# A change to a kernel

A Trainium2 kernel in raw Bass. Each change is traced through the code before it is run; then its result is given, and at the end why.

## The inputs

From the reference program:

~~~python
D_MODEL = 1024
BATCH = 1
SEQ = 1024
DEPTH = 2
CHUNK = 64
N_EVEN = (DEPTH + 1) // 2
N_ODD = DEPTH // 2
RMS_EPS = 1e-6
L2_EPS = 1e-6
F32 = jnp.float32
BRANCH_WIDTH = D_MODEL // 2
MIX_WIDTH = 2 * BRANCH_WIDTH
GDN_HEAD_DIM = 128
GDN_HEADS = BRANCH_WIDTH // GDN_HEAD_DIM
GDN_CONV = 4
SWA_HEAD_DIM = 64
SWA_Q_HEADS = BRANCH_WIDTH // SWA_HEAD_DIM
SWA_KV_HEADS = SWA_Q_HEADS // 4
SWA_KV_WIDTH = SWA_KV_HEADS * SWA_HEAD_DIM
SWA_WINDOW = 128
SWA_WINDOW_CHUNKS = SWA_WINDOW // CHUNK
REL_BUCKETS = 32
REL_MAX_DIST = SWA_WINDOW
S5_GROUP = 16
S5_GROUPS = BRANCH_WIDTH // S5_GROUP
S5_STATE = 64
RWKV_HEAD_DIM = 64
RWKV_HEADS = BRANCH_WIDTH // RWKV_HEAD_DIM
RWKV_DECAY_LORA = 64
RWKV_A_LORA = 64
RWKV_GN_EPS = 64e-5
RWKV_SHIFT_WIDTH = 3 * BRANCH_WIDTH + RWKV_DECAY_LORA + RWKV_A_LORA
EVEN_SIZES = (3 * BRANCH_WIDTH, GDN_HEADS, GDN_HEADS, BRANCH_WIDTH, BRANCH_WIDTH, SWA_KV_WIDTH, SWA_KV_WIDTH, BRANCH_WIDTH)
EVEN_COLS = sum(EVEN_SIZES)
~~~

The reference program's inputs, by name, type and shape:

~~~text
x: float32 [1, 1024, 1024]
even_norm: float32 [1, 1024]
even_w_in: float32 [1, 1024, 3336]
gdn_conv_w: float32 [1, 4, 1536]
gdn_a_log: float32 [1, 4]
gdn_dt_bias: float32 [1, 4]
gdn_out_norm: float32 [1, 128]
swa_q_norm: float32 [1, 64]
swa_k_norm: float32 [1, 64]
swa_sinks: float32 [1, 8]
even_w_out: float32 [1, 1024, 1024]
rel_bias: float32 [32, 8]
odd_norm: float32 [1, 1024]
odd_w_in: float32 [1, 1024, 3200]
s5_lambda_re: float32 [1, 32, 64]
s5_lambda_im: float32 [1, 32, 64]
s5_log_step: float32 [1, 32]
s5_b_re: float32 [1, 32, 64, 16]
s5_b_im: float32 [1, 32, 64, 16]
s5_c_re: float32 [1, 32, 16, 64]
s5_c_im: float32 [1, 32, 16, 64]
s5_d: float32 [1, 512]
s5_w_glu: float32 [1, 512, 1024]
rwkv_mu: float32 [1, 1664]
rwkv_w0: float32 [1, 512]
rwkv_w2: float32 [1, 64, 512]
rwkv_a0: float32 [1, 512]
rwkv_a2: float32 [1, 64, 512]
rwkv_k_k: float32 [1, 512]
rwkv_k_a: float32 [1, 512]
rwkv_r_k: float32 [1, 8, 64]
rwkv_ln_w: float32 [1, 512]
rwkv_ln_b: float32 [1, 512]
odd_w_out: float32 [1, 1024, 1024]
~~~

## The kernel

This version passes the check below. Parts that the changes do not touch are left out, as marked.

~~~python
from contextlib import ExitStack
import math
import numpy as np
import concourse.bass as bass
from concourse import mybir
F32 = mybir.dt.float32
F32R = mybir.dt.float32r
I32 = mybir.dt.int32
ALU = mybir.AluOpType
ACT = mybir.ActivationFunctionType
AX = mybir.AxisListType.X
D, T, P = 1024, 1024, 128
KT = D // P
NT = T // P
# ... lines 15 to 48 left out
    half, exact = 16, 8
# ... lines 50 to 58 left out
    for at, n, scale, eps in ((0, 8, 1, 64 * RMS_EPS), (8, 2, 1 / 64, RMS_EPS), (10, 4, 128, 128 * L2_EPS), (14, 4, 1, L2_EPS)):
# ... lines 60 to 78 left out
        self.ps = ctx.enter_context(nc.psum_tensor("banks", [P, 8, 512], F32))
    def sem(self, name, kept=False):
# ... lines 81 to 103 left out
    def at(self, col, shape, rows=(0, P)):
        n = int(np.prod(shape))
        (lo, area), = [(lo, area) for lo, hi, area in self.areas if lo <= col and col + n <= hi]
        v = area[rows[0]:rows[1], col - lo:col - lo + n]
        if len(shape) == 1:
            return v
        names = "abcd"[:len(shape)]
        return v.rearrange(f"p ({' '.join(names)}) -> p {' '.join(names)}", **{x: s for x, s in zip(names[1:], shape[1:])})
# ... lines 112 to 115 left out
A_BIG = 4224
A_F = [20608 + 4096 * i for i in range(7)]
A_T = 49280
GDN_INVERT = dict(blocks=A_F[3], lanes=A_F[3] + 1024, scratch=A_F[3] + 2048, corner=A_T + 3100)
R7_INVERT = [dict(blocks=blocks, scratch=A_F[6] + 1024, lanes=A_F[4] + 3072, corner=A_F[4] + 2048) for blocks in (A_F[6], A_F[4] + 1024)]
# ... lines 121 to 135 left out
def norm_transpose(co, tag, src, ahead, gained, gain=None, first=None, kept=None, stored=()):
# ... lines 137 to 148 left out
    summed, rooted, inverted, scaled, turned, gained_x, high, low_pool, low_dve, one_hot = (
        co.sem(f"{tag}_{x}") for x in ("summed", "rooted", "inverted", "scaled", "turned", "gained_x", "high", "low_pool", "low_dve", "one_hot"))
    sems = loaded + [summed, rooted, inverted, scaled, turned, gained_x, high, low_pool, low_dve, one_hot]
# ... lines 152 to 261 left out
    return dict(sync=sync, scalar=scalar, vector=vector, gpsimd=gpsimd, tensor=tensor, half_ready=half_ready, constants=constants, sems=sems)
def weight_slot(co, n):
    return co.at(A_F[5] + 1024 * (n % 3), (KT, P))
def project_ahead(co, tag, w, blocks, small=None):
    co.weights_in = [co.sem(f"{tag}_w{i}") for i in range(3)]
    co.small_in = co.sem(f"{tag}_small_in")
    co.w_split = [co.sem(f"{tag}_w_{x}") for x in ("high", "low")]
    co.projecting = co.weights_in + [co.small_in] + co.w_split
# ... lines 270 to 319 left out
def project(co, tag, w, blocks, conv_w=None, small=None, mu=None, also=None, beside=None, glu=None, norm=None):
# ... lines 321 to 336 left out
    high, low = co.w_split
# ... lines 338 to 361 left out
    banks = lambda b: co.ps[:, b:b + 2, :]
    co.u_spilled, co.finished, co.small_out = spilled, finished, small_out
    co.convolved = convolved
# ... lines 365 to 583 left out
def swa_norms(co, queries, key, gains, loads, later):
# ... lines 585 to 589 left out
    rows = co.at(A_T + 2048, (Q,))
    high, low = co.row_parts
    scale, eps = (co.at(A_CST + C_PARAM + i, (1,)) for i in range(2))
    pairs = co.pairs_r
    own_quarter = co.at(A_CST + C_QUARTER, (4,))
    quarters = [(slice(R * q, R * q + R), slice(Q * q, Q * q + Q)) for q in range(4)]
    paired, squared, summed, rooted, inverted, high_r, low_r, spread, normed, key_in, value_in, gates_in, other_in, expanded, q_squared, q_summed, q_kept = (co.sem(f"eq_{x}") for x in (
# ... lines 597 to 680 left out
    return dict(sync=sync, scalar=scalar, tensor=tensor, vector=vector, q_squared=(q_squared, HG), q_kept=(q_kept, 1), key_normed=(normed, 1), all_normed=(normed, N), value_in=(value_in, 16), gates_in=(gates_in, 16 * len(loads[2:])),
                expanded=(expanded, 1))
# ... lines 683 to 685 left out
    rows = slice(32 * b, 32 * b + 32)
    return nc.scalar.activation(dst[rows, first:first + 4, :], store[rows, first:first + 4, 32 * b:32 * b + 32], ACT.Copy)
def invert(co, tag, store, at, first_bank=0, four=False, pace=lambda t: t, paces={}, ready=None, free=None, second=37, zz_made=None):
# ... lines 689 to 696 left out
    half = [slice(0, 64), slice(64, 128)]
    bank = lambda rows, i, s: co.ps[rows, i, :].rearrange("p (m s) -> p m s", s=s)
    pair = [(first_bank + 2 * h * four, first_bank + 2 * h * four + 1) for h in range(2)]
    of_group = lambda g: first_bank + g % (4 if four else 2)
    cleared, chain, x_ready, v_ready, zeroed, x_placed, v_placed, y_made, y_out, z_made, x10_out, z_out, yy_made, yy_out, zz_out = (
        co.sem(f"{tag}_{x}") for x in ("cleared", "chain", "x_ready", "v_ready", "zeroed", "x_placed", "v_placed", "y_made", "y_out", "z_made",
                                       "x10_out", "z_out", "yy_made", "yy_out", "zz_out"))
    zz_made = zz_made or co.sem(f"{tag}_zz_made")
# ... lines 705 to 853 left out
    return dict(gpsimd=gpsimd, vector=vector, scalar=scalar, tensor=tensor, finished=finished, made=((zz_made, 4), (zz_out, 4)))
# ... lines 855 to 874 left out
def gdn_front(co, a_log, dt_bias):
# ... lines 876 to 891 left out
    rows = co.at(A_F[3] + 3072, (Q,))
    high, low = (co.rounded(f"k_rows_{n}", A_F[3] + 1024 * i, (T,)) for i, n in enumerate(("hi", "lo")))
# ... lines 894 to 896 left out
    n_st = co.at(A_F[4], (N, P))
    blocks = co.at(GDN_INVERT["blocks"], (N, 32))
    decay, scored = ([co.at(A_F[3] + 1024 + 1024 * i + 512 * c, (HG, P)) for c in range(2)] for i in range(2))
    strict = co.at(A_CST + C_UT0 + P, (P,)).rearrange("p (o t) -> p o t", o=1).to_broadcast([P, HG, P])
    ident, upper = co.at(A_CST + C_ID, (P,)), co.at(A_CST + C_UT0, (P,))
    bank = lambda b: co.ps[:, b, :].rearrange("p (h t) -> p h t", h=HG)
    loaded, on_act, on_dve, on_pe, squared, summed, rooted, inverted, high_r, low_r, spread, normed, cumulated, products, decayed, n_made, clipped, sliced, rowed, headed, dch = (
        co.sem(f"gdf_{x}") for x in ("loaded", "on_act", "on_dve", "on_pe", "squared", "summed", "rooted", "inverted", "high_r", "low_r", "spread", "normed",
                                     "cumulated", "products", "decayed", "n_made", "clipped", "sliced", "rowed", "headed", "dch"))
    co.n_sliced, co.n_made = sliced, n_made
# ... lines 907 to 910 left out
    def scalar(act):
# ... lines 912 to 916 left out
        def slices(c):
# ... lines 918 to 1031 left out
        for i, rows_ in enumerate((comb_rows, co.gc_rows)):
# ... lines 1033 to 1053 left out
    return dict(sync=sync, scalar=scalar, tensor=tensor, vector=vector)
def gdn_state(co, expanded, q_squared):
# ... lines 1056 to 1059 left out
    n_st = co.at(A_F[4], (NT * HG, P))
    G = A_BIG + 2112
    qk_at, kt_at, bv_at = ([co.at(G + 1536 * i + 512 * j, (HG, P)) for i in range(2)] for j in range(3))
    decay, grow = ([co.at(G + 3072 + 1024 * j + 512 * i, (HG, P)) for i in range(2)] for j in range(2))
    VN, R, S = co.at(G + 5120, (HG, P)), co.at(A_BIG + 15552, (HG, P)), co.at(A_T + 3072, (HG, P))
    ident, upper = co.at(A_CST + C_ID, (P,)), co.at(A_CST + C_UT0, (P,))
    incl = upper.rearrange("p (o t) -> p o t", o=1).to_broadcast([P, HG, P])
    bank = lambda b: co.ps[:, b, :].rearrange("p (h t) -> p h t", h=HG)
# ... lines 1068 to 1071 left out
    zeroed, ks, resid, vn_made, vn_out, outs, o_out, updated = (
        co.sem(f"gds_{x}") for x in ("zeroed", "ks", "resid", "vn_made", "vn_out", "outs", "o_out", "updated"))
    pairs = lambda c: [(2 * c + pair, pair, (2 * pair, 2 * pair + 1)) for pair in range(2)]
# ... lines 1075 to 1201 left out
    return dict(gpsimd=gpsimd, tensor=tensor, vector=vector, scalar=scalar)
# ... lines 1203 to 1207 left out
    co.skew = nc.dram_tensor("bias_by_query", (heads, 64 * 192), F32, kind="Internal").ap()
# ... lines 1209 to 1233 left out
    return dict(sync=sync, tensor=tensor, vector=vector)
# ... lines 1235 to 1240 left out
def swa_attend(co, sinks, zb, ahead, norms, late):
# ... lines 1242 to 1247 left out
    C, NC = 2, T // 64
# ... lines 1249 to 1254 left out
    scored, added, maxed, inverted, powered, normed, turned, pt_out, mixed, gated, dch = (
        co.sem(f"swa_{x}") for x in ("scored", "added", "maxed", "inverted", "powered", "normed", "turned", "pt_out", "mixed", "gated", "dch"))
    banks = co.ps[:, 4:4 + C, :].rearrange("p c (h t) -> p (c h) t", h=WB)
# ... lines 1258 to 1396 left out
    return dict(sync=sync, gpsimd=gpsimd, tensor=tensor, vector=vector, scalar=scalar)
NORM_PACES = dict(scalar=(0, 0.5, 4, 7), tensor=(3, 8, 10, 11), vector=(1, 2, 5, 7))
FINISH_PACES = dict(scalar=(0, 0, 0.2, 2.7, 5, 7), tensor=(0.1, 0.11, 4.5, 7, 8, 9), vector=(0, 0, 0.7, 3, 6.6, 9.6))
def delta_norm(co, x, gain, gate):
# ... lines 1401 to 1404 left out
    high, low = (co.rounded(f"eo_rows_{n}", here + 2048 + 1024 * i, (T,)) for i, n in enumerate(("hi", "lo")))
    rows = co.at(here, (Q,))
    own_quarter = co.at(A_CST + C_QUARTER, (4,))
    quarters = [(slice(32 * q, 32 * q + 32), slice(Q * q, Q * q + Q)) for q in range(4)]
    squared, summed, joined, rooted, inverted, high_r, low_r, spread, gated = (
        co.sem(f"eo_{n}") for n in ("squared", "summed", "joined", "rooted", "inverted", "high_r", "low_r", "spread", "gated"))
    normed = co.sem("eo_normed")
# ... lines 1412 to 1417 left out
        nc.scalar.activation(rows, rows, ACT.Sqrt, bias=co.at(co.eps_at[HEAD * RMS_EPS * L2_EPS], (1,)), scale=1.0 / HEAD).then_inc(rooted, 1)
# ... lines 1419 to 1465 left out
    return dict(scalar=scalar, tensor=tensor, vector=vector), normed, (gated, N)
def project_out(co, tag, w, mixed, hi_at, lo_at, res, dst, stored, paces, ready, freed, w_at, rows, early, fetched=False, fetch={}, keep=None, split=(), slots=range(KT), after=None, begin=0, split_made=(), banks_free=None):
# ... lines 1468 to 1485 left out
    summed, squared, rooted, rated = (co.sem(f"{tag}_{x}") for x in ("summed", "squared", "rooted", "rated"))
# ... lines 1487 to 1586 left out
    return dict(sync=sync, scalar=scalar, tensor=tensor, vector=vector)
def start(co):
    nc = co.nc
    co.constants_in, co.identity_in, set_ = co.sem("constants"), co.sem("identity"), co.sem("epsilons")
    co.xt = [co.rounded(f"xt_{n}", A_BIG + 8192 * i, (KT, T)) for i, n in enumerate(("hi", "lo"))]
    co.w_parts = [[co.rounded(f"w_{n}{i}", A_F[5] + 3072 + 2048 * m + 1024 * i, (KT, P)) for i in range(2)] for m, n in enumerate(("hi", "lo"))]
    co.small_parts = co.rounded("wsmall_parts", A_EARLY, (KT, 16))
    co.chunk_r = co.rounded("one_chunk", A_MISC + 992, (NT,))
    co.gc_rows = co.rounded("gc_rows", A_MISC + 864, (P,))
    co.gc_by_head = co.rounded("gc_by_head", A_BIG + 7744, (HG, P))
    co.row_parts = [co.rounded(f"rows_{n}", A_T + 1024 * i, (T,)) for i, n in enumerate(("hi", "lo"))]
    co.row_parts_big = [co.rounded(f"rows_big_{n}", A_BIG + 1024 * i, (T,)) for i, n in enumerate(("hi", "lo"))]
    co.row_parts_out = [co.rounded(f"rows_out_{n}", A_F[6] + 1024 * i, (T,)) for i, n in enumerate(("hi", "lo"))]
    co.two_pairs_r = co.rounded("two_pairs", A_T + 3632, (2, P))
    co.hot_r = co.rounded("one_hot", A_MISC + 832, (32,))
    co.pairs_r = co.rounded("pairs", A_BIG + 13504, (5, P))
    co.q_squares = co.at(A_T + 3600, (T // 4,))
    co.eps_at = {RMS_EPS: A_MISC + 568, GN_EPS: A_MISC + 569, 128 * L2_EPS: A_MISC + 570, 64 * RMS_EPS: A_MISC + 571, HEAD * RMS_EPS * L2_EPS: A_MISC + 572}
# ... lines 1605 to 1609 left out
def even_layer(co, a, cst, x, dst, following):
# ... lines 1611 to 1617 left out
    zg = nc.dram_tensor("even_gates", (2 * WB, P, T), F32, kind="Internal").ap()
# ... lines 1619 to 1633 left out
    w_in = [co.sem(f"eout_w{k}", kept=True) for k in range(3)]
    w_ahead = [(co.at(A_F[3] + 1024 * k, (D,)), a["even_w_out"][0][W + k * P:W + (k + 1) * P, :], sem) for k, sem in enumerate(w_in)]
    cleared = clearing(co, at=-20)
    norms = swa_norms(co, qb, kb, (qn, kn), [(kb, kvb[0]), (vb, kvb[1])] + [(zb[b], zg[WB + b]) for b in range(WB)], [(za[b], zg[b]) for b in range(WB)])
    side_by_side(co, cleared, norms, swa_attend(co, a["swa_sinks"][0], co.at(A_F[6], (WB, T)), w_ahead, norms, 10), gdn_state(co, norms["expanded"], norms["q_squared"]))
    kept = [co.at(A_F[4 if t < 4 else 3] + 1024 * (t % 4), (D,)) for t in range(NT)]
    out_stored = [co.sem(f"eout_stored{i}", kept=True) for i in range(3)]
    cleared = clearing(co, at=100)
    normed, delta_normed, gated = delta_norm(co, v, on, za)
# ... lines 1643 to 1648 left out
    return dict(gained=gained, kept=kept, stored=[(out_stored[i], 16 * len(range(i, NT, 3))) for i in range(3)])
SG, SP, SCH, SC8 = 32, 64, 16, 8
NPAIR = SG // 2
# ... lines 1652 to 1673 left out
        half = [co.at(A_F[0] + 3840, (2, P)), co.at(A_F[4] + 3840, (2, P))]
        whole = co.at(A_EARLY, (4, P))
        self.before = [[whole[:, 0:2, :], whole[:, 2:4, :]], half]
# ... lines 1677 to 1695 left out
    co.s5_loaded, co.b_in, co.d_in = (co.sem(f"s5_{x}", kept=True) for x in ("loaded", "b_in", "d_in"))
# ... lines 1697 to 1710 left out
    co.c_in = co.sem("s5_c_in")
    return [(co.s5.cnat[i][:, :, d, :], a[f"s5_c_{name}"][0].rearrange("g c p -> (g c) p").rearrange("(n q) p -> q n p", q=P), co.c_in)
            for i, name in enumerate(("re", "im")) for d in range(2)]
def s5_beside(co, a, u5, y5, ahead):
# ... lines 1715 to 1720 left out
    co.r7_loads = 16 * len(ahead)
    (step_out, rates, grown, angles, turned_angles, c_turned, c_taken, bp_made, ck_made, bp_turned, bp_taken, zeroed, k_made, k_out, placed,
     fed, scanned, made, y_out, cubed, tanhed, gelu, high, low, dch, ahead_in) = (co.sem(f"s5_{x}") for x in (
         "step_out", "rates", "grown", "angles", "turned_angles", "c_turned", "c_taken", "bp_made", "ck_made", "bp_turned", "bp_taken",
         "zeroed", "k_made", "k_out", "placed", "fed", "scanned", "made", "y_out", "cubed", "tanhed", "gelu", "high", "low", "dch", "ahead_in"))
    gelu_in, u_in, y_stored = ([co.sem(f"s5_{x}{b}") for b in range(WB)] for x in ("gelu_in", "u_in", "y_stored"))
    co.r7_loaded = ahead_in
# ... lines 1728 to 1761 left out
    def scalar(act):
# ... lines 1763 to 1787 left out
        def store_y(b):
            us = s.us[b % 2].rearrange("p (m g) t -> p m g t", g=2)
            for g in range(2):
                act.wait_ge(made, 2 * b + g + 1)
                nc.scalar.activation(us[:, :, g, :], co.ps[:, 4 + g, :].rearrange("p (m t) -> p m t", m=4), ACT.Copy).then_inc(y_out, 1)
            act.wait_ge(y_out, 2 * b + 2)
# ... lines 1794 to 1798 left out
        def high_of(b):
            act.wait_ge(gelu, b + 1)
            nc.scalar.activation(s.y_high[b], s.y[b], ACT.Copy).then_inc(high, 1)
# ... lines 1802 to 1829 left out
    def tensor(pe):
# ... lines 1831 to 1843 left out
        def kernels(b):
# ... lines 1845 to 1849 left out
            if b >= 2:
                pe.wait_ge(y_out, 2 * (b - 1))
# ... lines 1852 to 1867 left out
        def outputs(b):
# ... lines 1869 to 1871 left out
            if b == WB - 1:
                pe.wait_ge(y_out, 2 * b)
# ... lines 1874 to 1877 left out
            for m in range(4):
                for i in range(2):
                    for g in range(2):
                        rows = slice(64 * g, 64 * g + 64)
                        last = nc.tensor.matmul(out(g, m), s.ck[i][rows, 4 * b + m, 1:9, :].rearrange("p k c -> p (k c)"), s.before[i][m // 2][rows, m % 2, :], start=False, stop=m == 3 and i == 1)
                        if m == 3 and i == 1:
                            last.then_inc(made, 1)
# ... lines 1885 to 1912 left out
    def vector(dve):
# ... lines 1914 to 1975 left out
        for at, powers in ((4, (1, 2, 4)), (5, (8, 16)), (6, (32,)), (7, (64,))):
# ... lines 1977 to 1981 left out
            for m in powers:
                pairs = NPAIR // 2 if m == 64 else NPAIR
# ... lines 1984 to 1989 left out
        def scan(b):
# ... lines 1991 to 2007 left out
            if b:
                dve.wait_ge(made, 2 * b)
# ... lines 2010 to 2029 left out
        def low_of(b):
            dve.wait_ge(high, b + 1)
            tt(s.y_low[b], s.y[b], s.y_high[b].bitcast(F32), ALU.subtract).then_inc(low, 1)
# ... lines 2033 to 2055 left out
    return dict(sync=sync, gpsimd=gpsimd, scalar=scalar, tensor=tensor, vector=vector), dict(x=(s.y_high, s.y_low), low=low)
LOGW = -math.exp(-0.5)
class R7:
    def __init__(self, co, half):
# ... lines 2060 to 2075 left out
        self.n_st = co.at(A_BIG + 4096 * half, (NT * 4, P))
        self.blocks = co.at(R7_INVERT[half]["blocks"], (NT * 4, 32))
# ... lines 2078 to 2088 left out
def clearing(co, at=-2, still=None, only=None):
# ... lines 2090 to 2095 left out
    return dict(gpsimd=gpsimd, old=old)
def reusing(co, cleared, at):
    nc = co.nc
    reusable = co.sem("reusable")
    old = cleared["old"]
    cleared["old"] = ()
    def gpsimd(pool):
        yield 4.5
        nc.gpsimd.memset(co.at(A_MISC + 584, (1,)), 0.0).then_inc(reusable, 1)
    def waiting(eng):
        yield at
        eng.wait_ge(reusable, 1)
    co.release(old)
# ... lines 2109 to 2126 stand in the diff
    (started, halved, made, v_placed, tanhed, rated, mixed, kk_raw, squared, summed, rooted, inverted, high_r, low_r, spread, normed, paired, centred, shifted,
     e0_out, e2_out, e1_out, formed, bonus, bout, b_rated, used, zeroed, pairs_made, kept, sliced, dch) = (co.sem(f"r7p{half}_{y}") for y in (
         "started", "halved", "made", "v_placed", "tanhed", "rated", "mixed", "kk_raw", "squared", "summed", "rooted", "inverted", "high_r", "low_r", "spread", "normed",
         "paired", "centred", "shifted", "e0_out", "e2_out", "e1_out", "formed", "bonus", "bout", "b_rated", "used", "zeroed", "pairs_made",
         "kept", "sliced", "dch"))
    startm = co.at(A_CST + C_START, (T,))
# ... lines 2133 to 2138 stand in the diff
    high, low = x.row_parts
    pairs = co.two_pairs_r
    scale, eps = (co.at(A_CST + C_PARAM + 4 + i, (1,)) for i in range(2))
    own_quarter = co.at(A_CST + C_QUARTER, (4,))
    quarters = [(slice(32 * q, 32 * q + 32), slice(Q * q, Q * q + Q)) for q in range(4)]
    strict = co.at(A_CST + C_M4 + P, (P,)).bitcast(I32)
    def tensor(pe):
        at = paces["tensor"]
        for j in range(2):
            yield at["gates"][j]
# ... lines 2149 to 2156 left out
            for h in range(2):
                for part in range(2):
                    rows_ = slice(64 * part, 64 * part + 64)
                    last = nc.tensor.matmul(banks(2 * j + part)[:, h, :], x.w2a2[rows_, cols], x.wa[rows_, h * 512:(h + 1) * 512], start=True, stop=True)
                    if h:
                        last.then_inc(made, 1)
        yield at["sums"]
        pe.wait_ge(tanhed, 2 if half else 3)
        for j in range(2):
            pe.wait_ge(squared, j + 1)
            for own, of in quarters:
                last = nc.tensor.matmul(banks(sums_at)[own, 0, 0:Q], co.at(A_CST + C_SUM2 + 31 - 2 * j, (32,)), sq[j][:, of], start=j == 0, stop=j == 1)
            last.then_inc(summed, 1)
        for j in range(2):
            yield at["bonus"][j]
# ... lines 2172 to 2175 left out
            for h in range(2):
                last = nc.tensor.matmul(banks(bonus_at[j])[:, h, :], x.rk1[j], x.late[j][:, h * 512:(h + 1) * 512], start=True, stop=True)
            last.then_inc(bonus, 1)
        yield at["spread"]
        pe.wait_ge(paired, 1)
        pe.wait_ge(low_r, 4)
        for j in range(2):
            if not half or j:
                pe.wait_ge(bout, j if half else j + 1)
            for h in range(2):
                hs = slice(512 * h, 512 * h + 512)
                nc.tensor.matmul(banks(spread_at[j])[:, h, :], pairs[:, j, :], low[:, hs], start=True, stop=False)
                last = nc.tensor.matmul(banks(spread_at[j])[:, h, :], pairs[:, j, :], high[:, hs], start=False, stop=True)
            last.then_inc(spread, 1)
        for c in range(NT):
            yield at["pairs"](c)
# ... lines 2192 to 2206 stand in the diff
        yield at["start"]
        if half:
            nc.scalar.activation(x.v[:, 1, :], x.v3_made, ACT.Copy).then_inc(v_placed, 1)
        else:
            act.wait_ge(co.convolved, 7)
            act.wait_ge(co.r7_loaded, co.r7_loads)
            nc.scalar.activation(x.wa[0:64, :], x.wa[0:64, :], ACT.Tanh).then_inc(started, 1)
        for j in range(2):
            yield at["gates"][j]
            for part, (out, bias) in enumerate(((x.lw[j], "w0"), (x.b[:, j, :], "a0"))):
                act.wait_ge(made, 2 * j + part + 1)
# ... lines 2218 to 2223 left out
            nc.scalar.activation(x.late[j], x.b[:, j, :], ACT.Identity, bias=c_("omka", j), scale=c_("k_a", j)).then_inc(mixed, 1)
            nc.scalar.activation(x.kk[:, j, :], x.k[:, j, :], ACT.Copy, scale=c_("k_k", j)).then_inc(kk_raw, 1)
            nc.scalar.activation(sq[j], x.k[:, j, :], ACT.Square, scale=c_("k_k", j)).then_inc(squared, 1)
        yield at["root"]
        act.wait_ge(summed, 2)
        nc.scalar.activation(rows, banks(sums_at)[:, 0, 0:Q], ACT.Sqrt, bias=eps, scale=scale).then_inc(rooted, 1)
        for j in range(2):
            if j:
                yield at["high"]
                act.wait_ge(inverted, 1)
                for q, (_, of) in enumerate(quarters):
                    nc.scalar.activation(high[:, of], rows, ACT.Copy, scale=own_quarter[:, q:q + 1]).then_inc(high_r, 1)
            yield at["decay"][j]
# ... lines 2237 to 2242 left out
            nc.scalar.activation(x.late[j], x.late[j], ACT.Exp).then_inc(e2_out, 1)
        for c0, c1 in ((0, 3), (3, 6), (6, 8)):
            yield at["slices"](c1)
            act.wait_ge(kept, c1)
            for b in range(4):
                own = slice(32 * b, 32 * b + 32)
                nc.scalar.activation(x.blocks[own, 4 * c0:4 * c1, :], x.n_st[own, 4 * c0:4 * c1, 32 * b:32 * b + 32], ACT.Copy).then_inc(sliced, 1)
    def gpsimd(pool):
        at = paces["gpsimd"]
        for j in range(2):
            yield at["shift"][j]
            pool.wait_ge(centred, j + 1)
            pool.wait_ge(bonus, j + 1)
            nc.gpsimd.tensor_tensor(x.late[j], x.centred[j], x.lw[j], ALU.subtract).then_inc(shifted, 1)
        for j in range(2):
            yield at["rate"][j]
            pool.wait_ge(normed, j + 1)
            nc.gpsimd.tensor_tensor(x.b[:, j, :], x.b[:, j, :], x.kk[:, j, :], ALU.mult).then_inc(b_rated, 1)
        yield at["zero"]
        if half == 0:
            pool.wait_ge(spread, 2)
            pool.wait_ge(centred, 2)
            nc.gpsimd.memset(x.n_st, 0.0).then_inc(zeroed, 1)
        else:
            pool.wait_ge(used, 4)
            nc.gpsimd.memset(x.n_st, 0.0).then_inc(zeroed, 1)
            pool.wait_ge(used, 8)
            for ring in x.ring:
                nc.gpsimd.memset(ring, 0.0).then_inc(zeroed, 1)
    def vector(dve):
# ... lines 2273 to 2286 left out
        nc.vector.tensor_copy(pairs[:, 0:2, :].rearrange("p i (m c) -> p (i m) c", c=64), bc(co.at(A_CST + C_ROW, (4,)), 64)).then_inc(paired, 1)
        for j in range(2):
# ... lines 2289 to 2299 left out
            dve.wait_ge(squared, j + 1)
            dve.wait_ge(mixed, 2 * j + 2)
            link(tt(x.k[:, j, :], x.k[:, j, :], x.late[j], ALU.mult))
            tt(x.late[j], x.r[:, j, :], x.k[:, j, :], ALU.mult).then_inc(formed, 1)
        def bonus_of(j):
            dve.wait_ge(bonus, j + 1)
            if half and j:
                dve.wait_ge(v_placed, 1)
            tt(x.bon[:, j, :], wide(bonus_at[j]), x.v[:, j, :], ALU.mult).then_inc(bout, 1)
        def decayed(j):
            dve.wait_ge(e0_out, j + 1)
            tt(x.r[:, j, :], x.r[:, j, :], x.g[j], ALU.mult).then_inc(used, 1)
            dve.wait_ge(e1_out, j + 1)
            tt(x.k[:, j, :], x.k[:, j, :], x.centred[j], ALU.mult).then_inc(used, 1)
        def normal(j):
            dve.wait_ge(spread, j + 1)
            v = x.kk[:, j, :].rearrange("p (h t) -> p h t", h=2)
            tt(v, v, banks(spread_at[j]), ALU.mult).then_inc(normed, 1)
        yield at["root"]
# ... lines 2319 to 2321 left out
        yield at["low"]
        dve.wait_ge(inverted, 1)
        for q, (_, of) in enumerate(quarters):
            dve.wait_ge(high_r, q + 1)
            nc.vector.scalar_tensor_tensor(low[:, of], rows, own_quarter[:, q:q + 1], high[:, of].bitcast(F32), ALU.mult, ALU.subtract).then_inc(low_r, 1)
        bonus_of(1)
        yield at["decay"][0]
# ... lines 2329 to 2333 left out
        yield at["decay"][1]
        decayed(1)
        for j in range(2):
            yield at["second"][j]
            dve.wait_ge(b_rated, j + 1)
            dve.wait_ge(e2_out, j + 1)
            tt(x.b[:, j, :], x.b[:, j, :], x.centred[j], ALU.mult).then_inc(used, 1)
            yield at["late"][j]
            tt(x.kk[:, j, :], x.kk[:, j, :], x.late[j], ALU.mult).then_inc(used, 1)
        for c in range(NT):
# ... lines 2344 to 2354 stand in the diff
    nc = co.nc
    half = x.half
    mask = co.at(A_CST + C_M4, (3, P)).bitcast(I32)
    ident = co.at(A_CST + C_ID, (P,))
    tok = [[co.at(A_T + 384 * (2 * j + i), (3, P)) for i in range(2)] for j in range(2)]
    R, SA = (co.at(A_T + 1536 + 256 * i, (2, P)) for i in range(2))
    S = co.at(A_T + 2048 + 256 * half, (2, P))
    zeroed, turned, tok_out, pairs_made, kept, rs, r_out, solved, sa_out, ys, y_out, grown, added, updated, squared = sems.values()
    N = NT * half
    G = (NT - 1) * half
# ... lines 2365 to 2368 left out
    def gpsimd(pool):
        yield base - 9
        pool.wait_ge(prepared["v_placed"], 1)
        nc.gpsimd.memset(S, 0.0).then_inc(zeroed, 1)
    def tensor(pe):
        def unread(bank):
            nc.tensor.matmul(co.ps[:, bank, :].rearrange("p (a b) -> p a b", b=32), co.hot_r[:, 0:1].to_broadcast([P, P]),
                             co.hot_r.rearrange("p (o b) -> p o b", o=1).to_broadcast([P, 16, 32]), start=True, stop=True)
        def turn(c, j):
# ... lines 2378 to 2384 stand in the diff
                nc.tensor.transpose(turns[:, i * P:(i + 1) * P], src[:, j, c * P:(c + 1) * P], ident)
            nc.tensor.matmul(turns[:, 2 * P:3 * P], x.v[:, j, c * P:(c + 1) * P], x.centring, start=True, stop=True).then_inc(turned, 1)
        def pairs(c, j):
            ct = slice(c * P, (c + 1) * P)
            if N or c or j:
                pe.wait_ge(kept, 4 * (N + c) + 2 * j)
            for i, (key, query) in enumerate(((x.b, x.r), (x.k, x.kk), (x.k, x.r))):
                for a, rows in enumerate(halves):
                    last = nc.tensor.matmul(scores(2 * j + a)[:, i * P:(i + 1) * P], key[rows, j, ct], query[rows, j, ct], start=True, stop=True)
                    if i == 2:
                        last.then_inc(pairs_made, 1)
# ... lines 2396 to 2401 left out
        pairs(0, 0)
# ... lines 2403 to 2405 left out
        pairs(0, 1)
        pe.wait_ge(zeroed, 1 + half)
        for c in range(NT):
# ... lines 2409 to 2412 left out
            pe.wait_ge(kept, 4 * (N + c) + 4)
# ... lines 2414 to 2429 left out
            if c == 0:
                for inverse in ready:
                    pe.wait_ge(*inverse)
# ... lines 2433 to 2440 left out
            if N or c:
                pe.wait_ge(y_out, N + c)
# ... lines 2443 to 2462 left out
    def vector(dve):
        def keep(c, j):
            if N + c >= 2:
                dve.wait_ge(ys, N + c - 1)
            elif c + j == 0:
                dve.wait_ge(prepared["zeroed"], 3)
            for h in (2 * j, 2 * j + 1):
                dve.wait_ge(pairs_made, 4 * (N + c) + h + 1)
                nc.vector.copy_predicated(x.ring[c % 2][:, h, :, :], mask, scores(h).rearrange("p (s t) -> p s t", s=3)).then_inc(kept, 1)
# ... lines 2472 to 2495 left out
    def scalar(act):
# ... lines 2497 to 2505 left out
        for c in range(NT):
# ... lines 2507 to 2525 left out
            nc.scalar.activation(x.ysq[:, :, c * P:(c + 1) * P], out, ACT.Square).then_inc(squared, 1)
            nc.scalar.activation(x.kk[:, :, c * P:(c + 1) * P], out, ACT.Copy).then_inc(y_out, 1)
    return dict(gpsimd=gpsimd, tensor=tensor, vector=vector, scalar=scalar)
def gates_of(co, gates, base, free, gates_in):
    def sync(sp):
        yield base
        sp.wait_ge(*free)
        for half in range(2):
            x = R7(co, half)
            for j in range(2):
                sp.dma_start(x.zd[:, j, :], gates[WB + x.b0 + j]).then_inc(gates_in, 16)
        sp.wait_ge(gates_in, 16 * 4)
    co.gates_in = gates_in
    return dict(sync=sync)
def r7_finish(co, x, gated, first_bank, pace, after=None):
# ... lines 2541 to 2543 left out
    high, low = x.finish_rows
    pairs = co.two_pairs_r
    own_quarter = co.at(A_CST + C_QUARTER, (4,))
    quarters = [(slice(32 * q, 32 * q + 32), slice(Q * q, Q * q + Q)) for q in range(4)]
    summed, rooted, inverted, high_r, low_r, spread, scaled, done, dch = (co.sem(f"r7n{half}_{y_}") for y_ in ("summed", "rooted", "inverted", "high_r", "low_r", "spread", "scaled", "done", "dch"))
# ... lines 2549 to 2551 left out
    def tensor(pe):
        yield pace(0)
        if after is not None:
            pe.wait_ge(*after)
# ... lines 2556 to 2559 left out
        for j in range(2):
# ... lines 2561 to 2568 left out
            last.then_inc(spread, 1)
    def scalar(act):
# ... lines 2571 to 2575 left out
        for q, (_, of) in enumerate(quarters):
            nc.scalar.activation(high[:, of], rows, ACT.Copy, scale=own_quarter[:, q:q + 1]).then_inc(high_r, 1)
    def vector(dve):
# ... lines 2579 to 2584 left out
        for q, (_, of) in enumerate(quarters):
            dve.wait_ge(high_r, q + 1)
            nc.vector.scalar_tensor_tensor(low[:, of], rows, own_quarter[:, q:q + 1], high[:, of].bitcast(F32), ALU.mult, ALU.subtract).then_inc(low_r, 1)
        for j in range(2):
            y = x.kk[:, j, :]
            yield pace(5 + 3 * j)
            dve.wait_ge(spread, j + 1)
# ... lines 2592 to 2601 left out
def split_ahead(co, w, rows, mixed, mh, ml, wr, loads, loaded, base, fetched):
    nc = co.nc
    wh, wl = co.xt
    done, summed = co.finish_done, co.finish_summed
    high_m, low_m, high_w, low_w = (co.sem(f"oa_{x}") for x in ("high_m", "low_m", "high_w", "low_w"))
    N = len(mixed)
    def sync(sp):
        yield base + 1
        sp.wait_ge(summed, 1)
        for k, sem in enumerate(loaded):
            sp.dma_start(wr[k], w[rows[k]:rows[k] + P, :]).then_inc(sem, 16)
        for dst, src in loads:
            sp.dma_start(dst, src).then_inc(fetched, 16)
        sp.wait_ge(fetched, 16 * len(loads))
    def scalar(act):
        for k in range(N):
            yield base + 72.5 + 3 * k
            act.wait_ge(done, k + 1)
            nc.scalar.activation(mh[k], mixed[k], ACT.Copy).then_inc(high_m, 1)
            yield base + 74.5 + 3 * k
            act.wait_ge(loaded[k], 16)
            nc.scalar.activation(wh[:, k, :], wr[k], ACT.Copy).then_inc(high_w, 1)
    def vector(dve):
        for k in range(N):
            yield base + 73.2 + 3 * k
            dve.wait_ge(high_m, k + 1)
            nc.vector.tensor_tensor(ml[k], mixed[k], mh[k].bitcast(F32), ALU.subtract).then_inc(low_m, 1)
            yield base + 75 + 3 * k
            dve.wait_ge(high_w, k + 1)
            nc.vector.tensor_tensor(wl[:, k, :], wr[k], wh[:, k, :].bitcast(F32), ALU.subtract).then_inc(low_w, 1)
    return dict(sync=sync, scalar=scalar, vector=vector, made=(low_m, low_w), fetched=(fetched, 16 * len(loads)))
# ... lines 2633 to 2636 left out
def odd_layer(co, a, x, dst, tiles):
# ... lines 2638 to 2640 left out
    zg = nc.dram_tensor("odd_gates", (2 * WB, P, T), F32, kind="Internal").ap()
    oc = nc.dram_tensor("s5_out", (WB, P, T), F32, kind="Internal").ap()
# ... lines 2643 to 2645 left out
    blocks += [(at("zc", b), "turned_gate", zg[b]) for b in range(WB)] + [(at("zd", b), "gate", zg[WB + b]) for b in range(WB)]
    blocks += [(at("r", b), "shift", r[b]) for b in range(WB)] + [(ODD["wa"], "shift", co.at(A_F[4], (T,)))]
    first, second = R7(co, 0), R7(co, 1)
    blocks += [(at("k", b), "shift", k[b]) for b in range(WB)] + [(at("v", b), "shift", (v[:3] + [second.v3_made])[b]) for b in range(WB)]
    blocks += [(P * b, "glu", oc[b]) for b in range(WB)]
    cleared = clearing(co, at=2.5, still=co.projecting + [tiles["gained"]])
    norm = norm_transpose(co, "on", x, s5_ahead(co, a), **tiles)
    co.taken.extend(sem for sem, _ in tiles["stored"])
    norm_cleared = clearing(co, at=6, only=norm["sems"] + [sem for sem, _ in tiles["stored"]])
    s5, gelu = s5_beside(co, a, u5, y5, r7_ahead(co, a))
    project(co, "op", a["odd_w_in"][0], blocks, mu=a["rwkv_mu"][0], norm=norm, beside=together(s5, r7_prepare(co, first, BESIDE_GLU), cleared, norm_cleared),
            glu=dict(w=a["s5_w_glu"][0], gate=zg, x=gelu["x"], low=gelu["low"]))
    co.release(cleared["old"] + norm_cleared["old"])
    w_out = a["odd_w_out"][0]
    rows = [W, W + P, 0, P, 2 * P, 3 * P, W + 2 * P, W + 3 * P]
    s5_out = [co.at(A_F[4] + 3072, (T,)), co.at(A_BIG + 14336, (T,)), co.at(A_BIG + 15360, (T,)), zc[3]]
    mixed = r[:2] + s5_out + r[2:]
    high_at = [A_F[2] + 1024 * k for k in range(KT)]
    low_at = [A_F[1], A_F[1] + 1024] + [A_F[0] + 1024 * k for k in range(4)] + [A_F[1] + 2048, A_F[1] + 3072]
# ... lines 2665 to 2686 stand in the diff
          "rwkv_a2", "rwkv_k_k", "rwkv_k_a", "rwkv_r_k", "rwkv_ln_w", "rwkv_ln_b", "odd_w_out"]
def build(nc, a, cst, out):
    with ExitStack() as ctx:
        co = Core(nc, ctx)
        h = nc.dram_tensor("h_between_layers", (T, D), F32, kind="Internal").ap()
        start(co)
        tiles = even_layer(co, a, cst, a["x"][0], h, lambda: odd_ahead(co, a))
        odd_layer(co, a, h, out[0], tiles)
def kernel(**inputs):
# ... lines 2696 to 2702 left out
    out = nc.dram_tensor("out", (1, T, D), F32, kind="ExternalOutput").ap()
# ... lines 2704 to 2706 left out
~~~

## The check

Each version is built for the chip and then run in the instruction-level simulator with its race detector on. The run must end, and the outputs must be finite and agree with the reference within bounds. A version can fail by a data race, a semaphore race, a deadlock, NaN or inf, wrong values, a read of memory that it has not written, or a refusal by the build. The simulator fills memory that was never written with NaN and refuses most reads of bytes that still belong to an earlier tile. The race detector takes semaphore waits and drains, with what follows from them, as order. Queue order serves between TensorE's matmuls and transposes, except in the row-tile case below; on another engine it does not order a compute instruction's write after an earlier compute instruction's read, whatever the distance. It also counts as data races, when nothing orders them, two engines on one PSUM bank and 32-partition quadrant, reads included; two matmuls from different row tiles of one tiling mode into one bank and quadrant; and two Pool instructions in which different Q7 cores both read or both write the same 16 partitions, the cores being counted from each operand's start partition. A wait on an engine's compute instruction covers its earlier compute instructions. Most reads of SBUF or PSUM bytes last written under another tensor's name are refused, padding included.

## Change 1, to the kernel above

~~~diff
--- before.py
+++ after.py
@@ -2109,18 +2109,18 @@
     return dict(gpsimd=gpsimd, tensor=waiting, vector=waiting, scalar=waiting)
 def beside_preparation(d):
     return dict(
-        tensor=dict(gates=(0, 0), sums=8, bonus=(d + 6.5, d + 12.5), spread=d + 14.5, pairs=lambda c: d + 30 + c),
-        scalar=dict(start=0, gates=(1, 8), root=9, decay=(d + 8, d + 14), high=d + 13, slices=lambda c: d + 31 + c),
+        tensor=dict(gates=(0, 0), sums=8, bonus=(d + 6.5, d + 12.5), spread=d + 14.5, pairs=lambda c: d + 28 + 2.5 * (c // 2)),
+        scalar=dict(start=0, gates=(1, 8), root=9, decay=(d + 8, d + 14), high=d + 13, slices=lambda c: d + 29 + 1.25 * c),
         gpsimd=dict(shift=(d + 6, d + 12), rate=(d + 17, d + 19), zero=d + 26),
         vector=dict(start=0, scan=(d, d + 6), centre=(d + 2, d + 8), keys=(d + 4, d + 10), root=d + 12, low=d + 13.5, decay=(d + 15, d + 18.5), normal=(d + 16.5, d + 17.5),
-                    second=(d + 22, d + 25), late=(d + 23.5, d + 26.5), kept=lambda c: d + 30.5 + c))
+                    second=(d + 22, d + 25), late=(d + 23.5, d + 26.5), kept=lambda c: d + 28.5 + 2.5 * (c // 2)))
 BESIDE_GLU = dict(
     tensor=dict(gates=(24.5, 25), sums=25.5, bonus=(25.5, 26), spread=26.5, pairs=lambda c: 29),
     scalar=dict(start=24, gates=(24.75, 25.5), root=25.75, decay=(25.75, 26.5), high=26, slices=lambda c: 29),
     gpsimd=dict(shift=(27, 27.5), rate=(28, 28), zero=29),
     vector=dict(start=24, scan=(24.75, 25.5), centre=(25, 25.5), keys=(25, 25.5), root=25.75, low=26, decay=(26, 27), normal=(26.75, 26.75),
                 second=(27, 27.5), late=(27, 27.5), kept=lambda c: 29))
-def r7_prepare(co, x, paces):
+def r7_prepare(co, x, paces, pair_banks_free=()):
     nc = co.nc
     half, Q = x.half, T // 4
     c_ = lambda n, j: x.cols[n][:, x.b0 + j:x.b0 + j + 1]
@@ -2133,6 +2133,7 @@
     v3 = lambda ap: ap.rearrange("p (c t) -> p c t", t=P)
     banks = lambda i: co.ps[:, 2 + 2 * (i % 3):4 + 2 * (i % 3), :] if half else co.ps[:, 4 + 2 * (i % 2):6 + 2 * (i % 2), :]
     sums_at, bonus_at, spread_at = (1, (2, 3), (1, 2)) if half else (0, (1, 0), (1, 0))
+    pair_bank = lambda c: co.ps[:, 0:2, 2 * P * (c % 2):2 * P * (c % 2) + 2 * P] if half else banks(c)[:, :, 0:2 * P]
     wide = lambda i: banks(i).rearrange("p h t -> p (h t)")
     sq = x.sq
     rows = co.at(A_T + 3336, (Q,))
@@ -2192,15 +2193,15 @@
             if c == 0:
                 pe.wait_ge(used, 8)
                 pe.wait_ge(bout, 2)
-            if half and 1 <= c <= 2:
-                pe.wait_ge(normed, c)
+                for free in pair_banks_free:
+                    pe.wait_ge(*free)
             if not half and c == 0:
                 pe.wait_ge(normed, 2)
-            if c >= (3 if half else 2):
-                pe.wait_ge(kept, c - 2 if half else c - 1)
+            if c >= 2 and not (half and c % 2):
+                pe.wait_ge(kept, c if half else c - 1)
             for h in range(4):
                 j, rows_ = h // 2, slice(64 * (h % 2), 64 * (h % 2) + 64)
-                last = nc.tensor.matmul(banks(c)[:, h % 2, j * P:(j + 1) * P], x.b[rows_, j, c * P:(c + 1) * P], x.kk[rows_, j, c * P:(c + 1) * P], start=True, stop=True)
+                last = nc.tensor.matmul(pair_bank(c)[:, h % 2, j * P:(j + 1) * P], x.b[rows_, j, c * P:(c + 1) * P], x.kk[rows_, j, c * P:(c + 1) * P], start=True, stop=True)
             last.then_inc(pairs_made, 1)
     def scalar(act):
         at = paces["scalar"]
@@ -2344,11 +2345,11 @@
             yield at["kept"](c)
             if c == 0:
                 dve.wait_ge(zeroed, 1)
-            dve.wait_ge(pairs_made, c + 1)
+            dve.wait_ge(pairs_made, c // 2 * 2 + 2 if half else c + 1)
             nc.vector.copy_predicated(x.n_st[:, 4 * c:4 * c + 4, :].rearrange("p (j a) t -> p a j t", a=2),
                                       strict.rearrange("p (a j t) -> p a j t", a=1, j=1).to_broadcast([P, 2, 2, P]),
-                                      banks(c)[:, :, 0:2 * P].rearrange("p a (j t) -> p a j t", j=2)).then_inc(kept, 1)
-    return dict(tensor=tensor, scalar=scalar, gpsimd=gpsimd, vector=vector, sems=dict(v_placed=v_placed, kept=kept, zeroed=zeroed, sliced=sliced))
+                                      pair_bank(c).rearrange("p a (j t) -> p a j t", j=2)).then_inc(kept, 1)
+    return dict(tensor=tensor, scalar=scalar, gpsimd=gpsimd, vector=vector, sems=dict(v_placed=v_placed, used=used, zeroed=zeroed, sliced=sliced))
 def r7_state_sems(co):
     return {y: co.sem(f"r7s_{y}") for y in ("zeroed", "turned", "tok_out", "pairs_made", "kept", "rs", "r_out", "solved", "sa_out", "ys", "y_out", "grown", "added", "updated", "squared")}
 def r7_state(co, x, base, sems, prepared, ready=()):
@@ -2378,7 +2379,7 @@
             if N or c or j:
                 pe.wait_ge(tok_out, 2 * (N + c) + j)
             else:
-                pe.wait_ge(prepared["kept"], NT)
+                pe.wait_ge(prepared["used"], 8)
             if half == 0 and c < 6:
                 unread(2)
             for i, src in enumerate((x.b, x.k)):
@@ -2665,22 +2666,23 @@
     high, low = ([co.rounded(f"oa_m{n}{k}", at[k], (T,)) for k in range(2)] for n, at in (("h", high_at), ("l", low_at)))
     w_in = [co.sem(f"oout_w{k}", kept=True) for k in range(3)]
     cleared = clearing(co, at=4)
-    first_inverse, prepare = invert(co, "ri0", first.n_st, R7_INVERT[0]), r7_prepare(co, second, beside_preparation(33))
+    first_inverse = invert(co, "ri0", first.n_st, R7_INVERT[0])
+    prepare = r7_prepare(co, second, beside_preparation(33), first_inverse["made"])
     prepared = prepare["sems"]
     gates_in, zz_made, fetched = (co.sem(y) for y in ("r7_gates_in", "ri1_zz_made", "oa_fetched"))
-    again = reusing(co, cleared, at=60)
-    inverse = invert(co, "ri1", second.n_st, R7_INVERT[1], second=39, pace=lambda t: 80 + 1.4 * t, ready=(prepared["sliced"], 12), free=first_inverse["made"][0], zz_made=zz_made)
+    again = reusing(co, cleared, at=59)
+    inverse = invert(co, "ri1", second.n_st, R7_INVERT[1], second=39, pace=lambda t: 72 + 1.25 * t, ready=(prepared["sliced"], 12), free=first_inverse["made"][0], zz_made=zz_made)
     sems = r7_state_sems(co)
-    state, next_state = r7_state(co, first, 80, sems, prepared, first_inverse["made"]), r7_state(co, second, 160, sems, prepared, inverse["made"])
-    gates = gates_of(co, zg, 160, inverse["made"][0], gates_in)
-    finish = r7_finish(co, first, (co.gates_in, 64), 0, lambda t: 165 + 3.4 * t, after=(sems["squared"], NT))
-    ahead = split_ahead(co, w_out, rows, r[:2], high, low, [co.at(A_F[4] + 1024 * i, (D,)) for i in range(3)], [(s5_out[b], oc[b]) for b in range(1)], w_in, 160, fetched)
-    last_finish = r7_finish(co, second, None, 6, lambda t: 240 + max(t, 0.15), after=(sems["squared"], 2 * NT))
+    state, next_state = r7_state(co, first, 69, sems, prepared, first_inverse["made"]), r7_state(co, second, 149, sems, prepared, inverse["made"])
+    gates = gates_of(co, zg, 149, inverse["made"][0], gates_in)
+    finish = r7_finish(co, first, (co.gates_in, 64), 0, lambda t: 154 + 3.4 * t, after=(sems["squared"], NT))
+    ahead = split_ahead(co, w_out, rows, r[:2], high, low, [co.at(A_F[4] + 1024 * i, (D,)) for i in range(3)], [(s5_out[b], oc[b]) for b in range(1)], w_in, 149, fetched)
+    last_finish = r7_finish(co, second, None, 6, lambda t: 229 + max(t, 0.15), after=(sems["squared"], 2 * NT))
     side_by_side(co, cleared, first_inverse, prepare, again, state, inverse, gates, next_state, finish, ahead, last_finish,
                  project_out(co, "oout", w_out, mixed, high_at, low_at, x, dst,
                              co.output_stored, FINISH_PACES, {2: ahead["fetched"], 6: (co.finish_done, 1), 7: (co.finish_done, 2)}, (co.finish_scaled, 2), A_F[4],
                              rows=rows, early=6, fetched=w_in, fetch={2 + b: (s5_out[b], oc[b]) for b in range(1, WB)}, split=(high, low), slots=(0, 1, 2, 3, 6, 7, 4, 5),
-                             begin=240, split_made=ahead["made"], banks_free=(sems["y_out"], 2 * NT)))
+                             begin=229, split_made=ahead["made"], banks_free=(sems["y_out"], 2 * NT)))
 INPUTS = ["x", "even_norm", "even_w_in", "gdn_conv_w", "gdn_a_log", "gdn_dt_bias", "gdn_out_norm", "swa_q_norm", "swa_k_norm",
           "swa_sinks", "even_w_out", "rel_bias", "odd_norm", "odd_w_in", "s5_lambda_re", "s5_lambda_im", "s5_log_step",
           "s5_b_re", "s5_b_im", "s5_c_re", "s5_c_im", "s5_d", "s5_w_glu", "rwkv_mu", "rwkv_w0", "rwkv_w2", "rwkv_a0",
~~~

### Trace

1. The hunks in order.
 - `beside_preparation`: the pair, kept and slices paces move earlier and go two chunks at a time.
 - `r7_prepare` gains `pair_banks_free`.
 - `pair_bank(c)` is new: for half 1 it is banks 0 and 1, columns 256*(c%2) to +256; for half 0 it is `banks(c)[:, :, 0:256]`.
 - Pair loop on PE: the `normed` waits for half 1 go, waits on `pair_banks_free` come at c = 0, and the `kept` wait changes.
 - Vector loop: the wait on `pairs_made` and the PSUM operand change. The returned `sems` carry `used` instead of `kept`.
 - `turn` in `r7_state` waits for `used` 8 instead of `kept` 8.
 - `odd_layer`: `first_inverse["made"]` is passed in, and the bases move: 60 to 59, 80+1.4t to 72+1.25t, 80 to 69, 160 to 149, 165 to 154, 240 to 229.

2. Pair loop for half 0. `if c >= 2 and not (half and c % 2)` with half = 0 is c >= 2, and the value is c-1, as before. `banks(c)` cycles over banks 4-5 and 6-7; at c = 2 PE waits for `kept` 1, at c = 7 for `kept` 6. DVE waits for c+1. The tuple `pair_banks_free` is empty by default. Half 0 is unchanged.

3. Pair loop for half 1, counted by hand.
 - PE c = 0: waits `used` 8, `bout` 2 and both `made` entries, then writes columns 0..255 of banks 0 and 1. c = 1: no wait, columns 256..511.
 - DVE c = 0 and c = 1 wait `pairs_made` 0+2 = 2, then read.
 - PE c = 2: `kept` 2. c = 3: no wait. DVE c = 2, 3: `pairs_made` 4.
 - PE c = 6: `kept` 6. DVE c = 6, 7: `pairs_made` 8.
 Does PE write bank 0 while DVE reads its other columns? The Trainium skill's PSUM page makes any two engines on one bank and quadrant a collision, disjoint columns included. DVE starts only after both writes of a couple, and PE resumes only after both reads. That is strictly alternating.

4. Is a `start=True` at c = 1 harmful to c = 0's columns? The PSUM page says `first_mm` clears bits, not data, and each product here is one matmul with K = 64. Nothing accumulates, so the data of c = 0 stays.

5. Row tiles: `[:, h % 2, ...]` puts rows 0..63 into bank 0 and rows 64..127 into bank 1, since `rows_` starts at `64 * (h % 2)`. Each bank sees one row tile only. The increment rides on h = 3, and matmuls complete in order according to the TensorE page. Output is 128 columns within 512; the DVE view [128, 2, 256] rearranges to p a j t with j = 2, t = 128, matching the mask and destination.

6. Who else has banks 0 and 1? `first_inverse` uses `first_bank=0, four=False`, so `pair` is (0, 1) for both. The new wait at c = 0 covers `zz_made` 4 and `zz_out` 4, the last product and its evacuation by the names listed; the inner lines are left out. `state` consumes the inverse through the same tuple.
 Can this wait deadlock, because PE reaches pace 33+28 = 61 before the first inverse's own PE work is issued? Its pace is t itself. A bound follows from the passing code: the second inverse ran at 80+1.4t and `next_state`, base 160, waits on its results on PE at c = 0. So t was at most about 57 plus a small offset, with `second=39` against 37 for the first. The first therefore ends at about 57, before 61.

7. The second inverse also uses banks 0 and 1. Its start is gated by `ready=(prepared["sliced"], 12)`. ACT does `act.wait_ge(kept, c1)` for c1 = 3, 6, 8 and then four slices each: 12 in all. So `sliced` 12 implies `kept` 8, meaning every DVE read of the pair banks. The blocks it inverts come from those slices. Where PE first writes in `invert` is left out, but its products need inverted blocks, which follow `ready`.

8. Pace order of prepare. PE pairs: 61, 63.5, 66, 68.5. DVE kept: 61.5, 64, 66.5, 69. ACT slices: c1 = 3 at 65.75 (needs c = 2, at 64), c1 = 6 at 69.5 (needs c = 5, at 66.5), c1 = 8 at 72 (needs c = 7, at 69). Each consumer follows its producer. `used` 8 is issued at DVE 59.5, before 61. At 72 the second inverse also begins; `prepare` stands before `inverse` in the list, and pace(0) is not below 72.

9. `turn` now waits `used` 8. What did `kept` 8 protect? First PSUM banks 2 to 7, which the state uses from its first turn, `unread(2)` included.
 - Before: half 1 pairs lay in banks 2-7. Now they lie in 0-1, so only older uses matter.
 - Spread for half 1 is `banks(1)`, `banks(2)`: banks 4-7, read by `normal(j)`, increment `normed`.
 - Bonus is `banks(2)` and `banks(3)`: banks 6-7 and 2-3, read by `bonus_of`.
 - Sums: bank 4, read by ACT `rooted`, which DVE follows through the inversion.
 - Gates: read by ACT before `mixed`, on which DVE waits.
 `used` counts 4 from `decayed(0)` and `decayed(1)`, and 4 from the two trips of the second/late loop. By paces `normal` is at 49.5 and 50.5, and `second`/`late` from 55 on; the `kk` product of `late` needs the normed value. A wait on DVE covers its earlier instructions, so `used` 8 orders all of these before the turn.

10. The state itself on banks 0-1? It always ran beside the second inverse, which starts at pace 72 (formerly 80) and uses banks 0-1, so its banks are others; the bank definitions are left out. Its `scores` for four heads and `turns` thus do not meet the pair banks.

11. SBUF with `kept` 8 gone. State writes `tok` at A_T..A_T+1536, R and SA up to A_T+2048, S at A_T+2048. If row parts lie at A_T, their last readers are the spread matmuls, done before `normed` 2 and so before `used` 8. After `used` 8 prepare reads only second's `x.b`, `x.kk`, the mask, `n_st` and `blocks`; the first two are still needed by `next_state`, the last two by the second inverse, both beside or after the state. The state cannot have been overwriting them.

12. GpSimd: the memset of S now sits at pace 60 rather than 71, and waits `v_placed` 1, which is the early ACT copy. Prepare's memsets sit at 59 on the same queue: `used` 4, then 8, both issued by DVE at 59.5 or before, with no dependence on S. The rings then give `zeroed` = 1 + 2 = 3, the value `keep` waits for. No cycle.

13. Could interleaving close a cycle, since the state's PE steps from base 69 minus a few now mix with pairs at 66 and 68.5? In its first steps state PE waits for `used` 8, `tok_out`, `kept` of its own and `zeroed`; its DVE `keep` waits there for its own `pairs_made` and for the rings. Prepare's waits are only on its own DVE and PE steps, paced in order in step 8. Both chains are separately monotone in pace, and each state piece shifted by the same 11. The exact state paces are left out.

14. Reused semaphores: `again` waits at 59 on tensor, vector and scalar, with its GpSimd step at 4.5. State's visible earliest use is `base - 9` = 60, on GpSimd itself, whose own clear precedes it in the queue. The second inverse starts at 72. A state step on PE before 59 would need an offset beyond 10; the line is left out, but 59 sits just under 60.

15. Later shifts. Second inverse: with t about 57 it ends near 143, before 149; old slack scales from 160 to 149 by less than the end does. `gates`, `finish`, `ahead`, `last_finish` and `begin` all move by 11 together. `prepared["kept"]` is no longer exported, and the one visible reader was changed.

16. Weighing: the riskiest new access is the pair product in banks 0-1 between two inverses. It is closed before by `for free in pair_banks_free: pe.wait_ge(*free)` and after by `sliced` 12. The next is `turn` on `used` 8, closed by the queue position of the last `used`. No fault is visible; the residue lies in left-out paces. The forecast is that it passes.

Verdict before the run: it passes the check (chance of passing: 80 in 100).

### Result

The version passed the check. It also gave the right result on a Trainium2 chip.

## Why change 1 passed

A near version failed with a data race:

~~~text
PsumBankConflict: PSUM bank conflict (core 0): DVE READ(banks) and the earlier PE WRITE(banks) both use PSUM bank 0, partitions 0-31, and nothing orders them: the earlier instruction is PE instruction #4718 and engine DVE is only synchronized with PE instructions through #4711.
Prior Instruction I-9248 :  PE Matmult out=[dt.float32@banks_set+384:[[4096, 128], [1, 128]]] in=[dt.float32@features_51_set+21632:[[28672, 64], [1, 128]], dt.float32@features_51_set+23680:[[28672, 64], [1, 128]]] start_tensor_calc=True stop_tensor_calc=True tile_size=(64, 128) tile_position=(0, 0) 
[cut]
~~~

From that version to this one:

~~~diff
--- before.py
+++ after.py
@@ -2110,9 +2110,9 @@
 def beside_preparation(d):
     return dict(
-        tensor=dict(gates=(0, 0), sums=8, bonus=(d + 6.5, d + 12.5), spread=d + 14.5, pairs=lambda c: d + 30 + c),
-        scalar=dict(start=0, gates=(1, 8), root=9, decay=(d + 8, d + 14), high=d + 13, slices=lambda c: d + 31 + c),
+        tensor=dict(gates=(0, 0), sums=8, bonus=(d + 6.5, d + 12.5), spread=d + 14.5, pairs=lambda c: d + 28 + 2.5 * (c // 2)),
+        scalar=dict(start=0, gates=(1, 8), root=9, decay=(d + 8, d + 14), high=d + 13, slices=lambda c: d + 29 + 1.25 * c),
         gpsimd=dict(shift=(d + 6, d + 12), rate=(d + 17, d + 19), zero=d + 26),
         vector=dict(start=0, scan=(d, d + 6), centre=(d + 2, d + 8), keys=(d + 4, d + 10), root=d + 12, low=d + 13.5, decay=(d + 15, d + 18.5), normal=(d + 16.5, d + 17.5),
-                    second=(d + 22, d + 25), late=(d + 23.5, d + 26.5), kept=lambda c: d + 30.5 + c))
+                    second=(d + 22, d + 25), late=(d + 23.5, d + 26.5), kept=lambda c: d + 28.5 + 2.5 * (c // 2)))
 BESIDE_GLU = dict(
     tensor=dict(gates=(24.5, 25), sums=25.5, bonus=(25.5, 26), spread=26.5, pairs=lambda c: 29),
@@ -2198,6 +2198,6 @@
             if not half and c == 0:
                 pe.wait_ge(normed, 2)
-            if c >= 2:
-                pe.wait_ge(kept, c - 1)
+            if c >= 2 and not (half and c % 2):
+                pe.wait_ge(kept, c if half else c - 1)
             for h in range(4):
                 j, rows_ = h // 2, slice(64 * (h % 2), 64 * (h % 2) + 64)
@@ -2346,5 +2346,5 @@
             if c == 0:
                 dve.wait_ge(zeroed, 1)
-            dve.wait_ge(pairs_made, c + 1)
+            dve.wait_ge(pairs_made, c // 2 * 2 + 2 if half else c + 1)
             nc.vector.copy_predicated(x.n_st[:, 4 * c:4 * c + 4, :].rearrange("p (j a) t -> p a j t", a=2),
                                       strict.rearrange("p (a j t) -> p a j t", a=1, j=1).to_broadcast([P, 2, 2, P]),
~~~

The easiest place to break was half 1's pair banks. `pair_bank(c)` puts an even chunk c and chunk c+1 into the same banks 0 and 1, at column 0 and column 256. PE writing one chunk while DVE reads the other is a bank conflict although the columns are disjoint; the PSUM page and the check both state that rule.

Two lines keep it right. `dve.wait_ge(pairs_made, c // 2 * 2 + 2 if half else c + 1)` lets DVE read only after both chunks of a couple are written. `pe.wait_ge(kept, c if half else c - 1)`, on even c from 2, lets PE return only after both are read.

The near version had `dve.wait_ge(pairs_made, c + 1)`: DVE read an even chunk after its own products while PE wrote the odd chunk. The message fits that, though the reader's own line is cut: a write at `banks_set+384` (column 256+128, so an odd chunk with j = 1), 64 rows and `tile_position=(0, 0)`, against a DVE read of bank 0, partitions 0-31. DVE was synchronized only through #4711, and the write is #4718. The near version's `kept` c-1 also released PE before the couple's second read; the message shown does not report that one. The pace changes set the issue order, pairs and reads going by couples and starting 2 earlier; they add no wait.

The trace in hindsight. The forecast was right. Step 3 decided it: alternation by couples on banks 0 and 1, with the values recounted as 2, 4, 8 for `pairs_made` and 2, 6 for `kept`. Three steps are loose in wording, without effect on the verdict. Step 1 has the slices go two chunks at a time and move earlier, but they go by `1.25 * c` and stay at 72 for c1 = 8. Step 11 lists `blocks` among prepare's reads, but ACT writes them. Step 13 says that prepare waits only on its own DVE and PE steps, but at c = 0 its PE also waits for `first_inverse["made"]`, which step 6 treats, and its DVE for GpSimd's `zeroed`, whose memset step 12 treats.

Steps 6, 7, 10, 13, 14 and 15 rested on left-out lines of `invert` and `r7_state`; the bound "at most about 57" in step 6 is an estimate from paces, and step 11 reasoned from "If row parts lie at A_T". The pass settles that no deadlock, race or semaphore race arises there in the simulator; the chip gave the right result in its own run.

To carry over. When two chunks are packed into different columns of one PSUM bank and quadrant and both are written before either is read, check that the reader waits for the writes of both and that the writer waits for the reads of both, because the conflict goes by bank and quadrant.
